# A change to a kernel

A Trainium2 kernel in Tile for eight cores. Each change is traced through the code before it is run; then its result is given, and at the end why.

## The inputs

From the reference program:

~~~python
D_MODEL = 1024
BATCH = 1
SEQ = 1024
DEPTH = 1
N_MIXERS = 4
EPS = 1e-6
POOL_WINDOWS = (2, 4, 8, 16)
POOL_GROUP = D_MODEL // len(POOL_WINDOWS)
S5_GROUP = 16
S5_GROUPS = D_MODEL // S5_GROUP
S5_STATE = 64
S5_DT_MIN = 1e-3
S5_DT_MAX = 1e-1
LRU_WIDTH = D_MODEL
LRU_BLOCKS = 4
LRU_BLOCK = LRU_WIDTH // LRU_BLOCKS
LRU_CONV = 4
LRU_C = 8.0
SB_HEADS = 16
SB_HEAD_DIM = D_MODEL // SB_HEADS
SB_Q_BLOCK = 128
FFN_HIDDEN = 2816
FFN_CONV = 3
kernel_name = "interleaved_pool_s5_rglru_stickbreak_trunk"
~~~

The reference program's inputs, by name, type and shape, before any split over the cores:

~~~text
x: bfloat16 [1, 1024, 1024]
norm_mix_g: bfloat16 [1, 1024]
norm_ffn_g: bfloat16 [1, 1024]
pool_w: bfloat16 [1, 4, 256, 256]
pool_b: bfloat16 [1, 1024]
pool_scale: bfloat16 [1, 1024]
s5_lam_re: bfloat16 [0, 64, 64]
s5_lam_im: bfloat16 [0, 64, 64]
s5_log_dt: bfloat16 [0, 64]
s5_b_re: bfloat16 [0, 64, 64, 16]
s5_b_im: bfloat16 [0, 64, 64, 16]
s5_c_re: bfloat16 [0, 64, 16, 64]
s5_c_im: bfloat16 [0, 64, 16, 64]
s5_d: bfloat16 [0, 1024]
s5_w_out: bfloat16 [0, 1024, 2048]
s5_b_out: bfloat16 [0, 2048]
lru_w_in: bfloat16 [0, 1024, 2048]
lru_conv_w: bfloat16 [0, 4, 1024]
lru_conv_b: bfloat16 [0, 1024]
lru_w_a: bfloat16 [0, 4, 256, 256]
lru_b_a: bfloat16 [0, 1024]
lru_w_x: bfloat16 [0, 4, 256, 256]
lru_b_x: bfloat16 [0, 1024]
lru_lam: bfloat16 [0, 1024]
lru_w_out: bfloat16 [0, 1024, 1024]
sb_w_qkv: bfloat16 [0, 1024, 3072]
sb_q_g: bfloat16 [0, 64]
sb_k_g: bfloat16 [0, 64]
sb_w_o: bfloat16 [0, 1024, 1024]
ffn_w_in: bfloat16 [1, 1024, 5632]
ffn_conv_w: bfloat16 [1, 3, 5632]
ffn_conv_b: bfloat16 [1, 5632]
ffn_w_out: bfloat16 [1, 2816, 1024]
~~~

## The kernel

This version passes the check below.

~~~python
import numpy as np
import ml_dtypes
import concourse.bass as bass
from concourse import mybir
from concourse.libnrt import (
    PhysicalAddress,
    get_dma_mask_from_physical,
    logical_to_physical_core_id,
)
BF = mybir.dt.bfloat16
F32 = mybir.dt.float32
ALU = mybir.AluOpType
AF = mybir.ActivationFunctionType
WINDOWS = (2, 4, 8, 16)
EPS = 1e-6
P = 128
D = 1024
T = 256
TH = T + 2
HALO = 17
BW = 143
KT = D // P
NH = 1408
NJ = NH // P
HID = 2816
NODE = 128
NWARM = 24
NPOST = 2
def input_shard_spec():
    return {}
def _band(first):
    b = np.zeros((P, 4, BW), np.float32)
    for gi, w in enumerate(WINDOWS):
        for t in range(BW):
            cnt = min(w, t + 1) if first else w
            for s in range(max(0, t - w + 1), min(t, P - 1) + 1):
                b[s, gi, t] += 1.0 / cnt
            if t < P:
                b[t, gi, t] -= 1.0
    return b
def _halo():
    b = np.zeros((P, 4, HALO), np.float32)
    for gi, w in enumerate(WINDOWS):
        for i in range(HALO):
            s = i - HALO
            for j in range(HALO):
                t = j - 2
                if t - w + 1 <= s <= t:
                    b[i, gi, j] += 1.0 / w
                if s == t:
                    b[i, gi, j] -= 1.0
    return b
CB = 2 * BW
CK = CB
CH = CK + 2 * 15
CI = CH + 2 * HALO
CS = CI + P
CCOLS = CS + 2
def _table():
    inner, first, halo = _band(False), _band(True), _halo()
    tab = np.zeros((2, 2, P, CCOLS), np.float32)
    for v, band in enumerate((first, inner)):
        for h in range(2):
            t, gs = tab[v, h], slice(2 * h, 2 * h + 2)
            t[:, :CB] = band[:, gs].reshape(P, CB)
            t[:, CK:CH] = inner[:, gs, :15].reshape(P, 30)
            if v:
                t[:, CH:CI] = halo[:, gs].reshape(P, 2 * HALO)
                t[HALO - 2, CS] = t[HALO - 1, CS + 1] = 1.0
                t[32, CS : CS + 2] = 1.0
            t[:, CI:CS] = np.eye(P)
    return tab.reshape(4 * P, CCOLS).astype(ml_dtypes.bfloat16)
def kernel(tc, ins, outs):
    nc = tc.nc
    ET = mybir.EngineType
    x = ins["x"][0]
    out = outs[0][0]
    w_in = ins["ffn_w_in"][0]
    w_out = ins["ffn_w_out"][0]
    conv_w = ins["ffn_conv_w"][0]
    conv_b = ins["ffn_conv_b"][0]
    tab_d = nc.inline_tensor(_table(), name="pool_bands")
    with (
        tc.sbuf_pool(name="const", bufs=1) as cp,
        tc.sbuf_pool(name="work", bufs=4) as wp,
        tc.psum_pool(name="ps", bufs=6) as pp,
        tc.psum_pool(name="pso", bufs=2) as po,
    ):
        xt = [[cp.tile([P, 512], BF, name=f"x{t}_{o}") for o in range(2)] for t in range(2)]
        xh = cp.tile([P, 512], BF, name="xh")
        nc.vector.memset(xh[:], 0.0)
        xq = cp.tile([HALO, 2, 512], BF, name="xq")
        sel = cp.tile([P, TH], BF, name="sel")
        tab = cp.tile([P, CCOLS], BF, name="tab")
        pw = cp.tile([P, 4, 256], BF, name="pw")
        rows = cp.tile([33, 2, 512], BF, name="rows")
        vec = cp.tile([8, P], BF, name="vec")
        cw = cp.tile([2 * NJ, 4, P], BF, name="cw")
        chunks = [(0, 2), (2, 4), (4, 6), (6, 8), (8, 11)]
        wit = {
            (s, a, o): cp.tile([P, 4, (b - a) * P], BF, name=f"wi{s}_{a}_{o}") for a, b in chunks for s in range(2) for o in range(2)}
        wi = {}
        for a, b in chunks:
            for s in range(2):
                for j in range(a, b):
                    for k in range(KT):
                        wi[s, j, k] = wit[s, a, k // 4][:, k % 4, (j - a) * P : (j - a + 1) * P]
        wo = [cp.tile([P, NJ, 512], BF, name=f"wo{o}") for o in range(2)]
        pieces = [(0, 0, 256), (0, 256, 512), (1, 0, 256), (1, 256, 384), (1, 384, 512)]
        npc = len(pieces)
        gtile = [cp.tile([P, 8, 256], BF, name=f"gath{i}") for i in range(4)]
        gath = [g[:] for g in gtile[:3]] + [gtile[3][:, :, i * P : (i + 1) * P] for i in range(2)]
        hid = cp.tile([P, NJ, T], BF, name="hid")
        hidp = cp.tile([P, NJ, T], BF, name="hidp")
        dT = [cp.tile([P, 2, TH], BF, name=f"dT{i}") for i in range(2)]
        pwf = [cp.tile([P, 2, 256], BF, name=f"pwf{i}") for i in range(2)]
        x1g = [cp.tile([P, 2, TH], BF, name=f"x1g{i}") for i in range(4)]
        ssm = cp.tile([P, TH], F32, name="ssm")
        ssp = cp.tile([P, TH], F32, name="ssp")
        ones = cp.tile([P, P], BF, name="ones")
        epst = cp.tile([P, 1], F32, name="epst")
        def load_wi(arm, a, b, o, s):
            half = arm.logical % 2
            r0, c0 = (half ^ o) * 512, s * HID + half * NH
            nc.sync.dma_start(
                out=wit[s, a, o][:], in_=w_in[r0 : r0 + 512, c0 + a * P : c0 + b * P].rearrange("(k p) f -> p k f", p=P))
        with tc.manual_schedule(engines={ET.Activation}):
            for arm in tc.SwitchCoreId([ET.Activation], n=NODE):
                h0 = max(arm.logical % 8 // 2 * T - HALO, 0)
                nc.scalar.dma_start(out=xq[:], in_=x[h0 : h0 + HALO, :].rearrange("s (q f) -> s q f", q=2))
            nc.scalar.preload_act_table_set("natural_log_exp_and_others")
        for arm in tc.SwitchCoreId([ET.SP], n=NODE):
            r = arm.logical % 8
            t0, half = r // 2 * T, r % 2
            v0 = (2 * (t0 > 0) + half) * P
            h0 = t0 - HALO if t0 else 0
            q = nc.sync
            cols = [slice((half ^ o) * 512, (half ^ o) * 512 + 512) for o in range(2)]
            with tc.manual_schedule(engines={ET.SP}):
                for t in range(2):
                    for o in range(2):
                        q.dma_start(out=xt[t][o][:], in_=x[t0 + t * P : t0 + (t + 1) * P, cols[o]])
                q.dma_start(out=tab[:], in_=tab_d[v0 : v0 + P, :])
                q.dma_start(out=xh[0:32, :], in_=x[h0 : h0 + 32, cols[0]])
                q.dma_start(out=pw[:], in_=ins["pool_w"][0, 2 * half : 2 * half + 2].rearrange("g (k p) d -> p (g k) d", p=P))
                for o in range(2):
                    for s in range(2):
                        load_wi(arm, 0, 2, o, s)
                for s in range(2):
                    c0 = s * HID + half * NH
                    q.dma_start(
                        out=cw[s * NJ : (s + 1) * NJ, 0:3, :], in_=conv_w[:, c0 : c0 + NH].rearrange("k (t p) -> t k p", p=P))
                    q.dma_start(
                        out=cw[s * NJ : (s + 1) * NJ, 3, :], in_=conv_b[c0 : c0 + NH].rearrange("(t p) -> t p", p=P))
                for s in range(2):
                    load_wi(arm, 2, 4, 0, s)
        with tc.manual_schedule(engines={ET.Pool}):
            for arm in tc.SwitchCoreId([ET.Pool], n=NODE):
                c0 = arm.logical % 2 * 512
                for i, nm in enumerate(("pool_scale", "pool_b")):
                    nc.gpsimd.dma_start(out=rows[32:33, i, :], in_=ins[nm][0:1, c0 : c0 + 512])
                for i, nm in enumerate(("norm_mix_g", "norm_ffn_g")):
                    nc.gpsimd.dma_start(
                        out=vec[4 * i : 4 * i + 4, :], in_=ins[nm][0, c0 : c0 + 512].rearrange("(k p) -> k p", p=P))
        nc.vector.memset(ones[:], 1.0 / D)
        nc.vector.memset(sel[:], 0.0)
        nc.vector.memset(sel[32:33, :], 1.0)
        nc.vector.memset(epst[:], EPS)
        hchunks = [(0, 8), (8, 10), (10, 11)]
        nh = len(hchunks)
        with tc.collective(
            replica_groups=[list(range(8))],
            shared_outs=[hidp[:], x1g[2][:], x1g[3][:], ssp[:]] + [g[:] for g in gtile],
            sems=nh + npc + 1 + 2,
        ) as cc, tc.manual_schedule(engines={ET.PE, ET.Activation, ET.DVE, ET.Pool}):
            ident = tab[:, CI:CS]
            def pair():
                return [pp.tile([P, 512], F32, name="ps")[:, 0:TH] for _ in range(2)]
            def to_partner(items):
                for arm in tc.SwitchCoreId([ET.Pool], n=NODE):
                    ph = arm.pa.phys
                    pa = PhysicalAddress.from_phys(ph ^ 1)
                    for dst, src, sem in items:
                        cc.remote_dma(
                            dst, src, remote_sem=sem, pid=pa.pnc, routing_id=pa.rid,
                            dma_engine_mask=get_dma_mask_from_physical(ph, ph ^ 1))
            wps = pp.tile([P, 512], F32, name="ps")
            def warm(n):
                for i in range(n):
                    nc.tensor.matmul(wps[:, 0:P], ones[:], ones[:], start=True, stop=True)
            warm(NWARM)
            psb = po.tile([P, 512], F32, name="pso")
            nc.tensor.matmul(psb[:], sel[32:33, 0:P], rows[32:33, 0, :], start=True, stop=True)
            warm(11)
            psv = po.tile([P, 512], F32, name="pso")[:, 0:8]
            nc.tensor.matmul(psv, vec[:, :], ident[:8, :8], start=True, stop=True)
            ssd = cp.tile([P, 3], F32, name="ssd")
            ssa = cp.tile([P, 3], F32, name="ssa")
            sst = cp.tile([P, 3], F32, name="sst")
            lnr = cp.tile([P, 3], F32, name="lnr")
            rr = cp.tile([P, 3], F32, name="rr")
            nc.vector.memset(ssd[:], 0.0)
            nc.vector.memset(ssa[:], 0.0)
            b1 = cp.tile([P, 2, BW], BF, name="b1")
            b2 = cp.tile([P, 2, P], BF, name="b2")
            b0 = cp.tile([P, 2, HALO], BF, name="b0")
            nc.vector.memset(b0[:], 0.0)
            band = tab[:, 0:CB].rearrange("p (g t) -> p g t", g=2)
            pscb = cp.tile([P, 512], BF, name="pscb")
            def ssq_a(c, n, xa):
                sqa = wp.tile([P, 512], BF, name="sqa")
                nc.scalar.activation(sqa[:n], xa, AF.Square, accum_out=ssa[:n, c : c + 1])
            def ssq_d(c, n, xd):
                sqd = wp.tile([P, 512], BF, name="sqd")
                nc.vector.scalar_tensor_tensor(
                    out=sqd[:n], in0=xd, scalar=1.0, in1=xd, op0=ALU.mult, op1=ALU.mult, accum_out=ssd[:n, c : c + 1])
            ssq_a(0, P, xt[0][0][:])
            ssq_a(1, HALO, xq[:, 0, :])
            ssq_d(1, HALO, xq[:, 1, :])
            ssq_d(0, P, xt[0][1][:])
            nc.gpsimd.tensor_add(sst[:, 0:2], ssd[:, 0:2], ssa[:, 0:2])
            nc.gpsimd.tensor_mul(xh[32:33, :], rows[32:33, 0, :], rows[32:33, 1, :])
            ssq_a(2, P, xt[1][0][:])
            ssq_d(2, P, xt[1][1][:])
            nc.vector.tensor_copy(pscb[:], psb[:])
            nc.scalar.activation(sst[:, 2:3], ssa[:, 2:3], AF.Identity, bias=epst[:], scale=1.0 / D)
            nc.scalar.activation(lnr[:, 0:2], sst[:, 0:2], AF.Ln, bias=epst[:], scale=1.0 / D)
            nc.scalar.activation(lnr[:, 2:3], ssd[:, 2:3], AF.Ln, bias=sst[:, 2:3], scale=1.0 / D)
            nc.scalar.activation(rr[:, 0:2], lnr[:, 0:2], AF.Exp, scale=-0.5)
            nc.scalar.activation(rr[:, 2:3], lnr[:, 2:3], AF.Exp, scale=-0.5)
            nc.scalar.activation(
                b2[:, :, 0:15], tab[:, CK:CH].rearrange("p (g t) -> p g t", g=2), AF.Copy, scale=rr[:, 2:3])
            vecT = cp.tile([P, 8], F32, name="vecT")
            nc.vector.tensor_scalar(out=b1[:].rearrange("p g t -> p (g t)"), in0=tab[:, 0:CB], scalar1=rr[:, 0:1], scalar2=None, op0=ALU.mult)
            nc.vector.tensor_scalar(
                out=b0[:HALO].rearrange("p g t -> p (g t)"), in0=tab[:HALO, CH:CI], scalar1=rr[:HALO, 1:2], scalar2=None, op0=ALU.mult)
            nc.vector.tensor_scalar(out=b2[:, :, 15:], in0=band[:, :, 15:P], scalar1=rr[:, 2:3], scalar2=None, op0=ALU.mult)
            nc.scalar.copy(vecT[:], psv)
            nc.scalar.copy(sel[:33, 0:2], tab[:33, CS:CCOLS])
            sq = [cp.tile([P, 2, TH], BF, name=f"sq{i}") for i in range(2)]
            h2T = [cp.tile([P, 2, TH], BF, name=f"h2T{i}") for i in range(4)]
            gmix, gffn = vecT[:, 0:4], vecT[:, 4:8]
            def cs(c):
                return slice(c * P, (c + 1) * P)
            def pool_a(gi):
                v = pair()
                for k in range(2):
                    nc.tensor.matmul(v[k][:, 2:145], xt[0][0][:, cs(2 * gi + k)], b1[:, gi, :], start=True, stop=False, skip_group_check=True)
                for k in range(2):
                    nc.tensor.matmul(v[k][:, 0:17], xh[:, cs(2 * gi + k)], b0[:, gi, :], start=False, stop=False, skip_group_check=True)
                return v
            def pool_b(gi, v):
                for k in range(2):
                    nc.tensor.matmul(v[k][:, 130:258], xt[1][0][:, cs(2 * gi + k)], b2[:, gi, :], start=False, stop=True, skip_group_check=True)
            def proj_id(gi, v, o):
                nc.tensor.matmul(v[o][:, 2:130], xt[0][0][:, cs(2 * gi + o)], ident, start=True, stop=False, skip_group_check=True)
                nc.tensor.matmul(v[o][:, 130:258], xt[1][0][:, cs(2 * gi + o)], ident, start=False, stop=False, skip_group_check=True)
            def proj_sel(gi, v, o):
                nc.tensor.matmul(v[o], xh[:, cs(2 * gi + o)], sel[:], start=False, stop=False, skip_group_check=True)
            def proj_b(gi, v):
                for o in range(2):
                    for k in range(2):
                        nc.tensor.matmul(v[o], pwf[gi][:, k, cs(o)], dT[gi][:, k, :], start=False, stop=(k == 1), skip_group_check=True)
                for k in range(2):
                    g = gffn[:, 2 * gi + k : 2 * gi + k + 1]
                    if gi or not k:
                        nc.vector.tensor_mul(x1g[gi][:, k, :], v[k], g.broadcast_to([P, TH]))
                    else:
                        nc.scalar.activation(x1g[gi][:, k, :], v[k], AF.Identity, scale=g)
                for k in range(2):
                    nc.scalar.activation(sq[gi][:, k, :], v[k], AF.Square)
            def fold(gi, eng):
                eng.tensor_mul(
                    pwf[gi][:], pw[:, 2 * gi : 2 * gi + 2, :], pscb[:, gi * 256 : (gi + 1) * 256].unsqueeze(1).broadcast_to([P, 2, 256]))
            p0 = pair()
            p1 = [po.tile([P, 512], F32, name="pso")[:, 0:TH] for _ in range(2)]
            proj_id(0, p0, 0)
            proj_id(0, p0, 1)
            v0 = pool_a(0)
            proj_id(1, p1, 0)
            pool_b(0, v0)
            v1 = pool_a(1)
            pool_b(1, v1)
            proj_id(1, p1, 1)
            proj_sel(0, p0, 0)
            proj_sel(0, p0, 1)
            proj_sel(1, p1, 0)
            def evac_d(gi, k, v, eng):
                g = gmix[:, 2 * gi + k : 2 * gi + k + 1]
                if eng is nc.vector:
                    eng.tensor_mul(dT[gi][:, k, :], v[k], g.broadcast_to([P, TH]))
                else:
                    eng.activation(dT[gi][:, k, :], v[k], AF.Identity, scale=g)
            fold(0, nc.vector)
            fold(1, nc.gpsimd)
            evac_d(0, 0, v0, nc.vector)
            evac_d(0, 1, v0, nc.scalar)
            evac_d(1, 0, v1, nc.vector)
            evac_d(1, 1, v1, nc.scalar)
            proj_b(0, p0)
            proj_sel(1, p1, 1)
            proj_b(1, p1)
            x1T = cp.tile([P, 4, TH], BF, name="x1T")
            for k in range(4):
                nc.vector.tensor_copy(x1T[:, k, :], (p0 + p1)[k])
            nc.vector.tensor_copy(wit[0, 2, 1][0:1, 0, 0:1], x1T[0:1, 3, 0:1])
            def ffn_mm(v, s, j, src, ks=range(KT)):
                for k in ks:
                    nc.tensor.matmul(v[s], wi[s, j, k], src[k // 2][:, k % 2, :], start=(k == 0), stop=(k == KT - 1))
            pss = pp.tile([P, 512], F32, name="ps")
            def stat(gi):
                for k in range(2):
                    nc.tensor.matmul(pss[:, 0:TH], ones[:], sq[gi][:, k, :], start=(gi == 0 and k == 0), stop=(gi == 1 and k == 1))
            vj = [pair() for _ in range(NPOST)]
            for k in range(4):
                if k == 3:
                    stat(0)
                for s in range(2):
                    ffn_mm(vj[0], s, 0, x1g, range(k, k + 1))
            stat(1)
            for j in range(1, NPOST):
                for s in range(2):
                    ffn_mm(vj[j], s, j, x1g, range(4))
            nc.scalar.copy(ssm[:], pss[:, 0:TH])
            for arm in tc.SwitchCoreId([ET.SP], n=NODE):
                half = arm.logical % 2
                with tc.manual_schedule(engines={ET.SP}):
                    for a, b in chunks[1:]:
                        for o in range(a == 2, 2):
                            for s in range(2):
                                load_wi(arm, a, b, o, s)
                    for o in range(2):
                        k0, c0 = (half ^ o) * NH, half * 512
                        nc.sync.dma_start(out=wo[o][:], in_=w_out[k0 : k0 + NH, c0 : c0 + 512].rearrange("(k p) f -> p k f", p=P))
            xs = cc.sems[nh + npc + 1 :]
            to_partner([(x1g[2][:], x1g[0][:], xs[0]), (x1g[3][:], x1g[1][:], xs[0]), (ssp[:], ssm[:], xs[1])])
            cc.wait_inc(xs[0], 32, acquire=[x1g[2][:], x1g[3][:]])
            cc.wait_inc(xs[1], 16, acquire=[ssp[:]])
            psc2 = po.tile([P, 512], F32, name="pso")
            cwT = cp.tile([P, 4, 2 * NJ], F32, name="cwT")
            for k in range(4):
                nc.tensor.matmul(
                    psc2[:, k * 22 : (k + 1) * 22], cw[:, k, :], ident[:22, :22], start=(k == 0), stop=(k == 3), skip_group_check=True)
            tot = cp.tile([P, TH], F32, name="tot")
            nc.vector.tensor_add(tot[:], ssm[:], ssp[:])
            nc.vector.tensor_copy(cwT[:].rearrange("p k j -> p (k j)"), psc2[:, 0:88])
            for k in (4, 6):
                for j in range(NPOST):
                    for s in range(2):
                        ffn_mm(vj[j], s, j, x1g, range(k, k + 2))
            lns = cp.tile([P, TH], F32, name="lns")
            nc.scalar.activation(lns[:], tot[:], AF.Ln, bias=epst[:])
            rstb = cp.tile([P, TH], BF, name="rstb")
            nc.scalar.activation(rstb[:], lns[:], AF.Exp, scale=-0.5)
            nc.scalar.preload_act_table_set("silu_and_others")
            rb2 = rstb[:].unsqueeze(1).broadcast_to([P, 2, TH])
            zt = [wp.tile([P, 2, TH], BF, name="zt") for _ in range(NPOST)]
            def post(j, s):
                nc.vector.tensor_mul(zt[j][:, s, :], vj[j][s], rstb[:])
            for gi in range(2):
                for k in range(2):
                    nc.vector.tensor_mul(h2T[gi][:, k, :], x1g[gi][:, k, :], rstb[:])
            nc.vector.tensor_mul(h2T[2][:], x1g[2][:], rb2)
            post(0, 0)
            nc.vector.tensor_mul(h2T[3][:], x1g[3][:], rb2)
            post(0, 1)
            for j in range(1, NPOST):
                post(j, 0)
                post(j, 1)
            def taps(z, s, j):
                ji = s * NJ + j
                w = [cwT[:, i, ji : ji + 1] for i in range(4)]
                return [z[:, i : i + T] for i in range(3)], w, [wp.tile([P, T], BF, name=f"c{i}{s}") for i in range(3)]
            def stt(o, z, w, add):
                nc.vector.scalar_tensor_tensor(out=o[:], in0=z, scalar=w, in1=add[:], op0=ALU.mult, op1=ALU.add)
            def silu(p):
                sg = wp.tile([P, T], BF, name="sg")
                nc.scalar.activation(sg[:], p[1][:], AF.Silu)
                return sg
            def gate(p, sg):
                nc.vector.tensor_mul(hid[:, p[0], :], sg[:], p[2][:])
            prev = None
            for j in range(NJ):
                if j >= NPOST:
                    v = pair()
                    if j == NPOST:
                        for k in range(0, KT, 2):
                            for s in range(2):
                                ffn_mm(v, s, j, h2T, range(k, k + 2))
                    else:
                        for s in range(2):
                            ffn_mm(v, s, j, h2T)
                    z = v
                else:
                    z = [zt[j][:, 0, :], zt[j][:, 1, :]]
                zv, wv, cv = taps(z[0], 0, j)
                zg, wg, cg = taps(z[1], 1, j)
                nc.scalar.activation(cv[2][:], zv[2], AF.Identity, bias=wv[3], scale=wv[2])
                nc.scalar.activation(cv[1][:], zv[1], AF.Identity, scale=wv[1])
                hv = wp.tile([P, T], BF, name="hv")
                hg = wp.tile([P, T], BF, name="hg")
                last = j == NJ - 1
                if last:
                    sg = silu(prev)
                nc.scalar.activation(cg[2][:], zg[2], AF.Identity, bias=wg[3], scale=wg[2])
                if prev and not last:
                    sg = silu(prev)
                stt(cv[0], zv[0], wv[0], cv[2])
                if last:
                    gate(prev, sg)
                    nc.vector.tensor_add(hv[:], cv[0][:], cv[1][:])
                stt(cg[1], zg[1], wg[1], cg[2])
                if not last:
                    nc.vector.tensor_add(hv[:], cv[0][:], cv[1][:])
                stt(hg, zg[0], wg[0], cg[1])
                if prev and not last:
                    gate(prev, sg)
                prev = (j, hg, hv)
            gate(prev, silu(prev))
            to_partner([(hidp[:, a:b, :], hid[:, a:b, :], cc.sems[i]) for i, (a, b) in enumerate(hchunks)])
            for i, (a, b) in enumerate(hchunks):
                cc.wait_inc(cc.sems[i], 16, acquire=[hidp[:, a:b, :]])
            out_ps = []
            def resid(i):
                t, c0, c1 = pieces[i]
                for k in range(c0 // P, c1 // P):
                    nc.tensor.matmul(
                        out_ps[i][:, k * P - c0 : (k + 1) * P - c0], x1T[:, k, 2 + t * P : 2 + (t + 1) * P], ident,
                        start=(t > 0 and k == c0 // P), stop=False, skip_group_check=True)
            def mul(i, o, k0, k1):
                t, c0, c1 = pieces[i]
                src = hidp if o else hid
                for k in range(k0, k1):
                    nc.tensor.matmul(
                        out_ps[i], src[:, k, t * P : (t + 1) * P], wo[o][:, k, c0:c1],
                        start=(t == 0 and o == 0 and k == 0), stop=(o == 1 and k == NJ - 1), skip_group_check=True)
            for t, c0, c1 in pieces:
                out_ps.append(pp.tile([P, 512], F32, name="ps")[:, 0 : c1 - c0])
            for i in range(2):
                mul(i, 0, 0, 10)
            for i in range(npc):
                resid(i)
            for i in range(2):
                mul(i, 0, 10, 11)
            for i in range(2):
                mul(i, 1, 0, 11)
            for i in range(2, npc):
                mul(i, 0, 0, 11)
                mul(i, 1, 0, 11)
            for i in range(npc):
                nc.scalar.copy(gath[i][:, 0, :], out_ps[i])
            gsem = cc.sems[nh : nh + npc + 1]
            for arm in tc.SwitchCoreId([ET.Pool, ET.SP], n=2 * NODE):
                lg, ph = arm.logical, arm.pa.phys
                r = lg % 8
                def phys(q):
                    return logical_to_physical_core_id(lg - r + q, arm.node_id_4, trn_type="TRN2")
                def store(t, c0, g, r0, r1):
                    for h in range(2):
                        nc.sync.dma_start(
                            out=out.rearrange("(g t p) (h f) -> t h p g f", g=4, t=2, h=2)[t, h][:, r0 // 2 : r1 // 2, c0 : c0 + 256],
                            in_=g.rearrange("p (g h) f -> h p g f", h=2)[h][:, r0 // 2 : r1 // 2, :])
                def wait(sem, g, r0, r1):
                    n = sum(get_dma_mask_from_physical(phys(q), ph).bit_count() for q in range(r0, r1))
                    cc.wait_inc(sem, n, acquire=[g[:, r0:r1, :]])
                if r:
                    pa = PhysicalAddress.from_phys(phys(0))
                    for i in range(npc):
                        late = i == npc - 1 and r > 3
                        cc.remote_dma(
                            gath[i][:, r, :], gath[i][:, 0, :], remote_sem=gsem[i + late], pid=pa.pnc, routing_id=pa.rid,
                            dma_engine_mask=get_dma_mask_from_physical(ph, phys(0)))
                else:
                    for i in range(3):
                        wait(gsem[i], gath[i], 1, 8)
                        store(pieces[i][0], pieces[i][1], gath[i], 0, 8)
                    wait(gsem[3], gath[3], 1, 8)
                    wait(gsem[4], gath[4], 1, 4)
                    store(1, 256, gtile[3][:], 0, 4)
                    wait(gsem[5], gath[4], 4, 8)
                    store(1, 256, gtile[3][:], 4, 8)
~~~

## The check

Each version is built for the chip and then run in the instruction-level simulator with its race detector on. The run must end, and the outputs must be finite and agree with the reference within bounds. A version can fail by a data race, a semaphore race, a deadlock, NaN or inf, wrong values, a read of memory that it has not written, or a refusal by the build. The simulator fills memory that was never written with NaN and refuses most reads of bytes that still belong to an earlier tile. Tile gives a tile its slot at its first write; tiles of one tag take their slots in the order in which the code first writes them, while other ready work may be reordered; a deadlock over slots is found when the kernel is built.

## Change 1, to the kernel above

~~~diff
--- before.py
+++ after.py
@@ -95,7 +95,7 @@
         pw = cp.tile([P, 4, 256], BF, name="pw")
         rows = cp.tile([33, 2, 512], BF, name="rows")
         vec = cp.tile([8, P], BF, name="vec")
-        cw = cp.tile([2 * NJ, 4, P], BF, name="cw")
+        cw = cp.tile([8 * NJ, P], BF, name="cw")
         chunks = [(0, 2), (2, 4), (4, 6), (6, 8), (8, 11)]
         wit = {
             (s, a, o): cp.tile([P, 4, (b - a) * P], BF, name=f"wi{s}_{a}_{o}") for a, b in chunks for s in range(2) for o in range(2)}
@@ -115,8 +115,7 @@
         dT = [cp.tile([P, 2, TH], BF, name=f"dT{i}") for i in range(2)]
         pwf = [cp.tile([P, 2, 256], BF, name=f"pwf{i}") for i in range(2)]
         x1g = [cp.tile([P, 2, TH], BF, name=f"x1g{i}") for i in range(4)]
-        ssm = cp.tile([P, TH], F32, name="ssm")
-        ssp = cp.tile([P, TH], F32, name="ssp")
+        sqs = [cp.tile([P, TH], BF, name=f"sqs{i}") for i in range(2)]
         ones = cp.tile([P, P], BF, name="ones")
         epst = cp.tile([P, 1], F32, name="epst")
         def load_wi(arm, a, b, o, s):
@@ -148,10 +147,9 @@
                         load_wi(arm, 0, 2, o, s)
                 for s in range(2):
                     c0 = s * HID + half * NH
-                    q.dma_start(
-                        out=cw[s * NJ : (s + 1) * NJ, 0:3, :], in_=conv_w[:, c0 : c0 + NH].rearrange("k (t p) -> t k p", p=P))
-                    q.dma_start(
-                        out=cw[s * NJ : (s + 1) * NJ, 3, :], in_=conv_b[c0 : c0 + NH].rearrange("(t p) -> t p", p=P))
+                    o = 4 * NJ * s
+                    for k in range(3):
+                        q.dma_start(out=cw[o + k * NJ : o + (k + 1) * NJ, :], in_=conv_w[k, c0 : c0 + NH].rearrange("(t p) -> t p", p=P))
                 for s in range(2):
                     load_wi(arm, 2, 4, 0, s)
         with tc.manual_schedule(engines={ET.Pool}):
@@ -162,6 +160,9 @@
                 for i, nm in enumerate(("norm_mix_g", "norm_ffn_g")):
                     nc.gpsimd.dma_start(
                         out=vec[4 * i : 4 * i + 4, :], in_=ins[nm][0, c0 : c0 + 512].rearrange("(k p) -> k p", p=P))
+                for i in range(2):
+                    o, c0 = (4 * i + 3) * NJ, i * HID + arm.logical % 2 * NH
+                    nc.gpsimd.dma_start(out=cw[o : o + NJ, :], in_=conv_b[c0 : c0 + NH].rearrange("(t p) -> t p", p=P))
         nc.vector.memset(ones[:], 1.0 / D)
         nc.vector.memset(sel[:], 0.0)
         nc.vector.memset(sel[32:33, :], 1.0)
@@ -170,7 +171,7 @@
         nh = len(hchunks)
         with tc.collective(
             replica_groups=[list(range(8))],
-            shared_outs=[hidp[:], x1g[2][:], x1g[3][:], ssp[:]] + [g[:] for g in gtile],
+            shared_outs=[hidp[:], x1g[2][:], x1g[3][:], sqs[1][:]] + [g[:] for g in gtile],
             sems=nh + npc + 1 + 2,
         ) as cc, tc.manual_schedule(engines={ET.PE, ET.Activation, ET.DVE, ET.Pool}):
             ident = tab[:, CI:CS]
@@ -238,6 +239,7 @@
             nc.scalar.copy(vecT[:], psv)
             nc.scalar.copy(sel[:33, 0:2], tab[:33, CS:CCOLS])
             sq = [cp.tile([P, 2, TH], BF, name=f"sq{i}") for i in range(2)]
+            sqp = [cp.tile([P, TH], BF, name=f"sqp{i}") for i in range(2)]
             h2T = [cp.tile([P, 2, TH], BF, name=f"h2T{i}") for i in range(4)]
             gmix, gffn = vecT[:, 0:4], vecT[:, 4:8]
             def cs(c):
@@ -300,28 +302,27 @@
             proj_b(0, p0)
             proj_sel(1, p1, 1)
             proj_b(1, p1)
+            nc.vector.tensor_add(sqp[0][:], sq[0][:, 0, :], sq[0][:, 1, :])
+            nc.vector.tensor_add(sqp[1][:], sqp[0][:], sq[1][:, 0, :])
+            nc.vector.tensor_add(sqs[0][:], sqp[1][:], sq[1][:, 1, :])
             x1T = cp.tile([P, 4, TH], BF, name="x1T")
             for k in range(4):
-                nc.vector.tensor_copy(x1T[:, k, :], (p0 + p1)[k])
-            nc.vector.tensor_copy(wit[0, 2, 1][0:1, 0, 0:1], x1T[0:1, 3, 0:1])
+                nc.scalar.copy(x1T[:, k, :], (p0 + p1)[k])
+            nc.vector.tensor_copy(wit[0, 2, 1][0:1, 0, 0:1], sqs[0][0:1, 0:1])
             def ffn_mm(v, s, j, src, ks=range(KT)):
                 for k in ks:
                     nc.tensor.matmul(v[s], wi[s, j, k], src[k // 2][:, k % 2, :], start=(k == 0), stop=(k == KT - 1))
             pss = pp.tile([P, 512], F32, name="ps")
-            def stat(gi):
-                for k in range(2):
-                    nc.tensor.matmul(pss[:, 0:TH], ones[:], sq[gi][:, k, :], start=(gi == 0 and k == 0), stop=(gi == 1 and k == 1))
+            def stat(i):
+                nc.tensor.matmul(pss[:, 0:TH], ones[:], sqs[i][:], start=(i == 0), stop=(i == 1))
             vj = [pair() for _ in range(NPOST)]
             for k in range(4):
-                if k == 3:
-                    stat(0)
                 for s in range(2):
                     ffn_mm(vj[0], s, 0, x1g, range(k, k + 1))
-            stat(1)
             for j in range(1, NPOST):
                 for s in range(2):
                     ffn_mm(vj[j], s, j, x1g, range(4))
-            nc.scalar.copy(ssm[:], pss[:, 0:TH])
+            stat(0)
             for arm in tc.SwitchCoreId([ET.SP], n=NODE):
                 half = arm.logical % 2
                 with tc.manual_schedule(engines={ET.SP}):
@@ -333,23 +334,21 @@
                         k0, c0 = (half ^ o) * NH, half * 512
                         nc.sync.dma_start(out=wo[o][:], in_=w_out[k0 : k0 + NH, c0 : c0 + 512].rearrange("(k p) f -> p k f", p=P))
             xs = cc.sems[nh + npc + 1 :]
-            to_partner([(x1g[2][:], x1g[0][:], xs[0]), (x1g[3][:], x1g[1][:], xs[0]), (ssp[:], ssm[:], xs[1])])
+            to_partner([(x1g[2][:], x1g[0][:], xs[0]), (x1g[3][:], x1g[1][:], xs[0]), (sqs[1][:], sqs[0][:], xs[1])])
             cc.wait_inc(xs[0], 32, acquire=[x1g[2][:], x1g[3][:]])
-            cc.wait_inc(xs[1], 16, acquire=[ssp[:]])
+            cc.wait_inc(xs[1], 16, acquire=[sqs[1][:]])
             psc2 = po.tile([P, 512], F32, name="pso")
-            cwT = cp.tile([P, 4, 2 * NJ], F32, name="cwT")
-            for k in range(4):
-                nc.tensor.matmul(
-                    psc2[:, k * 22 : (k + 1) * 22], cw[:, k, :], ident[:22, :22], start=(k == 0), stop=(k == 3), skip_group_check=True)
-            tot = cp.tile([P, TH], F32, name="tot")
-            nc.vector.tensor_add(tot[:], ssm[:], ssp[:])
-            nc.vector.tensor_copy(cwT[:].rearrange("p k j -> p (k j)"), psc2[:, 0:88])
+            cwT = cp.tile([P, 2, 4, NJ], F32, name="cwT")
+            nc.tensor.matmul(psc2[:, 0 : 8 * NJ], cw[:], ident[: 8 * NJ, : 8 * NJ], start=True, stop=True)
+            nc.vector.tensor_copy(cwT[:].rearrange("p s k j -> p (s k j)"), psc2[:, 0 : 8 * NJ])
             for k in (4, 6):
                 for j in range(NPOST):
                     for s in range(2):
                         ffn_mm(vj[j], s, j, x1g, range(k, k + 2))
+                    if k == 4 and j == 0:
+                        stat(1)
             lns = cp.tile([P, TH], F32, name="lns")
-            nc.scalar.activation(lns[:], tot[:], AF.Ln, bias=epst[:])
+            nc.scalar.activation(lns[:], pss[:, 0:TH], AF.Ln, bias=epst[:])
             rstb = cp.tile([P, TH], BF, name="rstb")
             nc.scalar.activation(rstb[:], lns[:], AF.Exp, scale=-0.5)
             nc.scalar.preload_act_table_set("silu_and_others")
@@ -368,8 +367,7 @@
                 post(j, 0)
                 post(j, 1)
             def taps(z, s, j):
-                ji = s * NJ + j
-                w = [cwT[:, i, ji : ji + 1] for i in range(4)]
+                w = [cwT[:, s, i, j : j + 1] for i in range(4)]
                 return [z[:, i : i + T] for i in range(3)], w, [wp.tile([P, T], BF, name=f"c{i}{s}") for i in range(3)]
             def stt(o, z, w, add):
                 nc.vector.scalar_tensor_tensor(out=o[:], in0=z, scalar=w, in1=add[:], op0=ALU.mult, op1=ALU.add)
~~~

### Trace

1. The hunks, in diff order.
 - `cw` goes from `[22, 4, 128]` to `[88, 128]` BF.
 - `ssm`, `ssp` (F32) are dropped; `sqs[0]`, `sqs[1]` (`[128, 258]` BF) are added.
 - On SP, the strided `conv_w` load and the `conv_b` load become three `conv_w` row loads per `s`.
 - On Pool, two `conv_b` loads into `cw` are added.
 - `shared_outs` names `sqs[1][:]` in place of `ssp[:]`.
 - `sqp` scratch, two BF tiles, is added.
 - Three vector adds build `sqs[0]`; the `x1T` copies move to ScalarE; the gate copy into `wit[0, 2, 1]` reads `sqs[0]`.
 - `stat(i)` is one matmul; `stat(0)` moves after the `vj[1]` matmuls, and the copy to `ssm` goes.
 - `to_partner` and `wait_inc(xs[1], 16)` carry `sqs`; one matmul replaces four into `psc2`; `cwT` is `[P, 2, 4, NJ]`; `tot` goes; `stat(1)` runs inside the `k == 4` pass; Ln reads `pss`.
 - `taps` indexes `cwT[:, s, i, j : j + 1]`.

2. Is every row of `cw` written before the matmul over `cw[:]`? SP has `o = 4 * NJ * s`, that is 0 and 44, with rows `o + k * NJ` for k = 0..2. For s=0 these are 0–10, 11–21, 22–32; for s=1 they are 44–54, 55–65, 66–76. Pool has `o = (4 * i + 3) * NJ`, that is 33 and 77, writing 33–43 and 77–87. The union is 0–87 with no overlap, equal to `8 * NJ` = 88. Both queues are traced before the matmul, and Tile orders the read behind each DMA. No row stays NaN.

3. Are the sources right? `conv_w[k, c0 : c0 + NH]` has 1408 elements, viewed `(t p) -> t p` as `[11, 128]`, the destination shape. Pool's `c0 = i * HID + half * NH` equals SP's `s * HID + half * NH`. Reassigning `c0` on Pool comes after the last use of the old `c0` in that arm, and the next arm sets it again. On SP, rebinding `o` harms nothing: `cols` is already built and the last loads pass `load_wi(arm, 2, 4, 0, s)` a literal. A cast would be allowed only from Pool, but the old SP line loaded the same `conv_b` into BF `cw`, so source and destination share a dtype.

4. Does the transpose give the columns `taps` expects? `cw[:]` is stationary with K=88, M=128; `ident[:88, :88]` is moving with N=88; the output is `psc2[:, 0:88]`, 352 bytes in one bank. Column `44*s + 11*k + j` holds row `s, k, j`. `cwT` flattened as `(s k j)` has the same strides. First: s=0, i=0, j=0 is column 0. Middle: s=0, i=3, j=5 is 38, inside bias rows 33–43. Last: s=1, i=3, j=10 is 87. The bias stays at `w[3]`, a `[P, 1]` F32. With one matmul, `start=True, stop=True` is a complete group.

5. Who writes `sqs[0]`, and is the sum complete? ScalarE writes `sq[gi][:, k, :]` in `proj_b`. Then `sqp[0] = sq[0][0] + sq[0][1]`, `sqp[1] = sqp[0] + sq[1][0]`, `sqs[0] = sqp[1] + sq[1][1]`: all four channel blocks once. The Trainium skill warns that VectorE's DRAIN does not make a same-engine read after write safe, so the chain needs semaphores; Tile supplies them from the tracked accesses. Both inputs of each add start at partition 0, so the quadrant hazard does not arise. These are elementwise BF adds, like the `hv` add, not an accumulator output.

6. Does the statistic keep its value? Previously each core reduced F32 over its 512 channels and added the partner's reduction. Now `ones` (1/1024) contracts `sqs[0]` and `sqs[1]` into `pss`, summing the squares of all 1024 channels over 1024. Ln adds `epst` once, scale defaulting to 1. The BF rounding of partial sums is a relative error below about half a percent per partition, averaged over 128 partitions and halved by the -0.5 exponent; `rstb` is BF already. Values hold.

7. Is the exchange sound? `sqs[1]` is listed in `shared_outs` and no local instruction writes it, so a remote arrival meets no local writer. Nothing rewrites `sqs[0]` after the third add, so the outgoing read has no later overwrite. The two `x1g` sends still add 32 to `xs[0]`, and the one `sqs` send adds 16 to `xs[1]`, on the same mask. `acquire=[sqs[1][:]]` precedes the trace of `stat(1)`, the only reader. `xs[1]` has one sender and one threshold.

8. Can the PE order deadlock the cores? PE runs `vj` k=0..3, `stat(0)`, the `cw` transpose, then k=4 j=0 (waits `xs[0]`), then `stat(1)` (waits `xs[1]`). The sends need `x1g[0]`, `x1g[1]`, `sqs[0]`, which depend on `proj_b` and the adds, all before those PE waits. The local send no longer depends on `stat(0)` at all. No cycle between partners.

9. Does moving the first write of `pss` break the `ps` tag? With 6 slots the first writes are wps, p0 (2), v0 (2), v1 (2), then `vj[0]` (2), `vj[1]` (2), `pss`. v1's second tile takes the slot of `wps`, whose last access is the warm loop. The four v0/v1 tiles free when `dT` is evacuated and serve `vj`; `pss` then needs a p0 slot. p0 frees after `x1g`, `sq` and `nc.scalar.copy(x1T...)`, none of which wait on `stat`. If slots rotate instead, `vj[0]` waits for those same copies: still no cycle. For j=2, `pair()` can use the other p0 slot and one freed by Ln or by `post(0, ...)`. Those need `rstb`, which needs `stat(1)`, and that precedes j=2 on PE.

10. Does the `pso` tag still turn over? Its order is psb, psv, p1 (2), `psc2`. `psc2` needs p1's first tile freed, now by ScalarE copy k=2. Those copies follow the `sq` activations on ScalarE and wait for PSUM from `proj_b`. The next ScalarE work is Ln, later. Closed.

11. Is the `pss` group intact across the gap? `stat(0)` has `start=True`, `stat(1)` has `start=False, stop=True`. Between them PE writes `psc2` and the `vj` banks. The skill says `first_mm` clears bits for one 2 KiB bank × quadrants, and live tiles each hold their own bank, so the bits in `pss` survive. Ln reads after the `stop`, ordered by Tile, and ScalarE may read PSUM.

12. Is the gate copy still harmless? It reads `sqs[0][0:1, 0:1]` and writes one element of `wit[0, 2, 1]`. `chunks[1:]` begins with a=2, where `range(a == 2, 2)` is o=1 only, so s=0 loads that tile whole after the copy. The copy waits for no SP load, so there is no cycle.

13. Leftover names: `ssm`, `ssp`, `tot` and `ji` have no remaining reader. SBUF shrinks: 3 × 1032 and 768 bytes leave, 4 × 516 arrive.

14. No fault was found in the traced places. The riskiest new access is PE reading `sqs[1]` in `stat(1)`, closed by `cc.wait_inc(xs[1], 16, acquire=[sqs[1][:]])`. Next is `pss` taking a slot late, closed by `nc.scalar.copy(x1T[:, k, :], (p0 + p1)[k])`, which waits on nothing behind it. The forecast is that the version passes.

Verdict before the run: it passes the check (chance of passing: 90 in 100).

### Result

The version passed the check.

## Why change 1 passed

A near version read memory that it had not written, or went out of bounds:

~~~text
concourse.bass_interp.WorkerFailure: Worker process crashed during simulation: 1 (exit code 1), 2 (exit code 1), 3 (exit code 1), 4 (exit code 1), 5 (exit code 1), 6 (exit code 1), 7 (exit code 1), 8 (exit code 1)
Worker 1 raised ValueError: cw_118: access pattern [[1408, 3], [1, 1408]] at element offset 0, with 2-byte elements, spans bytes [0, 2816) of each partition, counted from the tensor's first byte there, but the tensor's bytes there are [0, 256). On trn2 a run past the end does not wrap into the next partition: it lands on whatever is allocated after the tensor in the same one. Keep the access inside the tensor, or allocate one tensor that covers the whole range
[cut]
~~~

From that version to this one:

~~~diff
--- before.py
+++ after.py
@@ -149,7 +149,6 @@
                     c0 = s * HID + half * NH
                     o = 4 * NJ * s
-                    q.dma_start(
-                        out=cw[o : o + 3 * NJ, :].rearrange("(k t) p -> k t p", k=3), in_=conv_w[:, c0 : c0 + NH].rearrange("k (t p) -> k t p", p=P))
-                    q.dma_start(out=cw[o + 3 * NJ : o + 4 * NJ, :], in_=conv_b[c0 : c0 + NH].rearrange("(t p) -> t p", p=P))
+                    for k in range(3):
+                        q.dma_start(out=cw[o + k * NJ : o + (k + 1) * NJ, :], in_=conv_w[k, c0 : c0 + NH].rearrange("(t p) -> t p", p=P))
                 for s in range(2):
                     load_wi(arm, 2, 4, 0, s)
@@ -162,4 +161,7 @@
                     nc.gpsimd.dma_start(
                         out=vec[4 * i : 4 * i + 4, :], in_=ins[nm][0, c0 : c0 + 512].rearrange("(k p) -> k p", p=P))
+                for i in range(2):
+                    o, c0 = (4 * i + 3) * NJ, i * HID + arm.logical % 2 * NH
+                    nc.gpsimd.dma_start(out=cw[o : o + NJ, :], in_=conv_b[c0 : c0 + NH].rearrange("(t p) -> t p", p=P))
         nc.vector.memset(ones[:], 1.0 / D)
         nc.vector.memset(sel[:], 0.0)
~~~

The near version broke at the loading of `conv_w` into the repacked `cw = cp.tile([8 * NJ, P], BF, name="cw")`. Each partition now holds 128 BF elements, or 256 bytes, and the three taps lie 11 partitions apart.

The near version wrote them with one DMA to `cw[o : o + 3 * NJ, :].rearrange("(k t) p -> k t p", k=3)`. Dim 0 is then the tap, with a step of 11 × 128 = 1408 elements. The `t` and `p` dims merge into `[1, 1408]`. The message prints this as `[[1408, 3], [1, 1408]]`. Each partition's run is 1408 × 2 = 2816 bytes against the tensor's 256.

The message states that a run past the row's end stays in the same partition. The Trainium skill's DMA page states that too, and adds that partitions come from dim 0 alone.

The passing line is `q.dma_start(out=cw[o + k * NJ : o + (k + 1) * NJ, :]`, once per tap. Each destination has 11 partitions of 128 elements, so dim 0 is the partition and the run is exactly 256 bytes.

The bias rows on the Pool queue start at 33 and 77. With the taps they cover rows 0 to 87, so the matmul over `cw[:]` reads no unwritten row. Moving the bias to Pool is not what the message required.

On a chip. No chip run of this version is shown, and a pass in the simulator leaves that open.

The trace in hindsight. Steps 2 and 3 decided the place that mattered: they counted rows 0–87 and matched each load to `[11, 128]`. They did not test which dim carries the partition, which is what broke the near version.

Step 6 is false in "below about half a percent per partition". One BF rounding can reach 2^-8, about 0.39%, and three adds give a worst case near 1.2%. The averaging and the pass leave its conclusion standing.

Step 9 is false in "Those need `rstb`" as far as Ln goes. Ln reads `pss` and comes before `rstb`, so the slot that it frees needs only `stat(1)`; only `post(0, ...)` needs `rstb`. `stat(1)` still precedes j=2 on PE, so no cycle follows.

Step 12 is false in "The copy waits for no SP load". Through `sqs[0]`, `sq` and `p0` it depends on SP's earlier loads of `xt`, `xh`, `tab` and `pw`. Those are issued before the load it gates, so no cycle follows.

The result settles, in the simulator, the doubts over slots, semaphores and precision.

To carry over. When a tile is repacked so that several row groups share the partition axis, check each DMA's SBUF side: dim 0 must be the partition and the remaining dims must fit in one partition's row. Otherwise split the load into one DMA per group.
